# A change to a kernel

A Trainium2 kernel in Tile. Each change is traced through the code before it is run; then its result is given, and at the end why.

## The inputs

From the reference program:

~~~python
D_MODEL = 1024
BATCH = 1
SEQ = 512
DEPTH = 2
GRID_W = 64
CTX_LEN = 256
D_FF = ((8 * D_MODEL // 3 + 255) // 256) * 256
HALF_STEP = 0.5
N_MOD = 9
RMS_EPS = 1e-6
NEG_INF = -1e30
CONV_CH = D_MODEL // 4
CONV_K = 3
POOL_CH = D_MODEL // 4
POOL_WINDOWS = (2, 4, 8, 16)
POOL_GROUP = POOL_CH // 4
NA_HEAD_DIM = 64
NA_CH = D_MODEL // 2
NA_HEADS = NA_CH // NA_HEAD_DIM
NA_KH_MAX = 8
NA_KW = 16
NA_QC = 16
NA_KB = NA_QC + NA_KW - 1
D_MIX = CONV_CH + POOL_CH + NA_CH
OFF_B = CONV_CH
OFF_C = 2 * CONV_CH
OFF_P = 3 * CONV_CH
OFF_Q = 3 * CONV_CH + POOL_CH
OFF_K = OFF_Q + NA_CH
OFF_V = OFF_K + NA_CH
D_IN = OFF_V + NA_CH
kernel_name = 'hybrid_conv_pool_neighbourhood_macaron_dit'
_drawn_inputs = setup_inputs
def setup_inputs(seed: int = 0) -> dict:
    key = jax.random.key(seed)
    ks = jax.random.split(key, 16)
    f32 = jnp.float32
    nrm = lambda k, shape, s: jax.random.normal(k, shape, f32) * s
    return {
        'x': nrm(ks[0], (BATCH, SEQ, D_MODEL), 1.0),
        'c': nrm(ks[1], (BATCH, D_MODEL), 1.0),
        'ctx': nrm(ks[2], (BATCH, CTX_LEN, D_MODEL), 1.0),
        'c_ctx': nrm(ks[3], (D_MODEL,), 1.0),
        'w_mod': nrm(ks[4], (DEPTH, D_MODEL, N_MOD * D_MODEL), 0.5 * D_MODEL ** -0.5),
        'b_mod': nrm(ks[5], (DEPTH, N_MOD * D_MODEL), 0.01),
        'norm_g': 1.0 + nrm(ks[6], (DEPTH, 3, D_MODEL), 0.02),
        'ffn_w_in': nrm(ks[7], (DEPTH, 2, D_MODEL, 2 * D_FF), D_MODEL ** -0.5),
        'ffn_w_out': nrm(ks[8], (DEPTH, 2, D_FF, D_MODEL), D_FF ** -0.5),
        'w_in': nrm(ks[9], (DEPTH, D_MODEL, D_IN), D_MODEL ** -0.5),
        'conv_w': nrm(ks[10], (DEPTH, CONV_K, CONV_CH), CONV_K ** -0.5),
        'pool_w': nrm(ks[11], (DEPTH, len(POOL_WINDOWS), POOL_GROUP, POOL_GROUP), POOL_GROUP ** -0.5),
        'pool_scale': 1.0 + nrm(ks[12], (DEPTH, POOL_CH), 0.1),
        'rpb': nrm(ks[13], (DEPTH, NA_HEADS, 2 * NA_KH_MAX - 1, 2 * NA_KW - 1), 0.1),
        'w_out': nrm(ks[14], (DEPTH, D_MIX, D_MODEL), D_MIX ** -0.5),
        'final_g': 1.0 + nrm(ks[15], (D_MODEL,), 0.02),
    }
def setup_inputs(seed=0):
    import zlib
    import numpy as np
    out = dict(_drawn_inputs(seed))
    spreads = {}
    factors = {'b_mod': 3.664, 'norm_g': 4.777, 'pool_scale': 10.053, 'rpb': 55.624, 'final_g': 8.216}
    for name, (base, spread) in spreads.items():
        noise = np.random.default_rng([zlib.crc32(name.encode()), seed]).standard_normal(out[name].shape)
        drawn = base * np.exp(spread * noise) if base else spread * noise
        out[name] = __import__('jax').numpy.asarray(drawn.astype(out[name].dtype))
    for name, factor in factors.items():
        out[name] = (out[name] * factor).astype(out[name].dtype)
    return out
~~~

## The kernel

This version passes the check below. Parts that the changes do not touch are left out, as marked.

~~~python
import heapq
import numpy as np
import concourse.bass as bass
from concourse import mybir
F32 = mybir.dt.float32
F32R = mybir.dt.float32r
AF = mybir.ActivationFunctionType
OP = mybir.AluOpType
AX = mybir.AxisListType
PSUM = bass.MemoryType.PSUM
DRAM = bass.MemoryType.DRAM
P = 128
D = 1024
KT = 8
NX = 512
NCTX = 256
T = NX + NCTX
NF = 22
DEPTH = 2
EPS = 1e-6
CHUNKS = [[0, 1]] + [list(range(2 + 4 * i, 6 + 4 * i)) for i in range(5)]
UNIT = 1024
FFN_UNITS = 66
MIX_UNITS = 20
LAYER_UNITS = 2 * FFN_UNITS + MIX_UNITS + 8
MIX_TILES = [None, 8, 12, 4, 0, 9, 13, 2, 6, None, 10, 14, 5, 1, 11, 15, 3, 7]
X, C = (0, 512, 0), (512, 256, 1)
XA, XB = (0, 256, 0), (256, 256, 0)
C_C, C_B, C_G, C_FG, C_CW, C_PS, C_PW = 0, 16, 160, 208, 216, 228, 232
NPAR = 232 + 512
K_ID, K_MASK, K_INV, K_EDGE = 0, 128, 224, 226
NCONST = 226 + 32
def flat(ap):
    return ap.rearrange("p a c -> p (a c)")
class Builder:
    NSTG, NHL, NG, NWM = 4, 6, 6, 3
    def __init__(self, tc, nc, ins, out):
        self.tc, self.nc, self.ins, self.out = tc, nc, ins, out
        self.cnt = 0
        self.t = self.base = 0.0
        self.events = []
        self.busy = False
        self.ready = set()
        self.sqs = {}
        self.sq_rest = None
        self.mod_done = set()
    def nm(self, s):
        self.cnt += 1
        return f"{s}_{self.cnt}"
    def bank(self):
        return self.psum.tile([P, 512], F32, tag="b", name=self.nm("b"))
    def tmp(self):
        return self.work.tile([P, 512], F32, tag="tmp", name=self.nm("tmp"))
    def small(self, n):
        return self.pers.tile([P, n], F32, tag="small", bufs=16, name=self.nm("sm"))
    def mixt(self, shape, tag, bufs, dt=F32):
        return self.mix.tile(shape, dt, tag=tag, bufs=bufs, name=self.nm(tag))
    def defer(self, us, fn, tag=None):
        self.cnt += 1
        heapq.heappush(self.events, (max(self.t, self.base) + us, self.cnt, tag, fn))
    def take(self, e):
        self.busy, busy = True, self.busy
        self.base, base = e[0], self.base
        e[3]()
        self.base, self.busy = base, busy
    def adv(self, cols):
        self.t += cols / 2400.0
        while not self.busy and self.events and self.events[0][0] <= self.t:
            self.take(heapq.heappop(self.events))
    def flush(self, until, *tags):
        while not until():
            e = min(x for x in self.events if x[2] in tags)
            self.events.remove(e)
            heapq.heapify(self.events)
            self.take(e)
    def flush_tag(self, tag, *more):
        self.flush(lambda: all(e[2] != tag for e in self.events), tag, *more)
    def flush_all(self):
        while self.events:
            self.take(heapq.heappop(self.events))
    def init_stream(self):
        order = []
        for l in range(DEPTH):
            b = l * LAYER_UNITS
            order += range(b, b + FFN_UNITS + MIX_UNITS)
            wo = list(range(b + FFN_UNITS + MIX_UNITS, b + FFN_UNITS + MIX_UNITS + 8))
            order += wo + wo
            order += range(b + FFN_UNITS + MIX_UNITS + 8, b + LAYER_UNITS)
        self.order = order
        self.w_dma = self.w_split = self.w_used = self.w_base = 0
        self.w_limit = 4
        self.stg, self.hl, self.w_low = {}, {}, {}
    def w_load(self, upto):
        while self.w_dma < min(upto, len(self.order)):
            t = self.pers.tile([P, UNIT], F32, tag="stg", bufs=self.NSTG, name=self.nm("stg"))
            self.nc.sync.dma_start(t, self.ins["w"][self.order[self.w_dma]])
            self.stg[self.w_dma] = t
            self.w_dma += 1
    def w_prep(self, upto):
        while self.w_split < min(upto, self.w_limit, len(self.order)):
            u = self.w_split
            self.w_load(u + 1)
            t = self.pers.tile([P, 2, 8, P], F32R, tag="hl", bufs=self.NHL, name=self.nm("hl"))
            self.nc.scalar.copy(flat(t[:, 0]), self.stg[u])
            self.hl[u] = self.w_low[u] = t
            self.w_split += 1
            self.defer(1.2, lambda u=u: self.w_rest(u), "low")
    def w_rest(self, u):
        if u in self.w_low:
            t = self.w_low.pop(u)
            self.nc.vector.tensor_tensor(flat(t[:, 1]), self.stg.pop(u), flat(t[:, 0]).bitcast(F32), OP.subtract)
            self.defer(1.0, lambda: self.w_load(u + 1 + self.NSTG), "load")
    def w_next(self, more=False):
        if not more:
            self.w_base = self.w_used
        u = self.w_used
        self.w_prep(max(self.w_base + self.NHL - 1, u + 1))
        for i in sorted(self.w_low):
            if i <= u:
                self.w_rest(i)
        self.w_used += 1
        return self.hl.pop(u)
    def w_free(self):
        self.w_base += 1
        self.w_prep(self.w_base + self.NHL - 1)
    def mm(self, w, b, xs, first, last):
        mm = self.nc.tensor.matmul
        whi, wlo = w[:, 0, b, :], w[:, 1, b, :]
        for o, hi, lo in xs:
            mm(o, whi, hi, start=first, stop=False)
            mm(o, whi, lo, start=False, stop=False)
        for o, hi, lo in xs:
            mm(o, wlo, hi, start=False, stop=last)
        self.adv(3 * sum(x[1].shape[-1] for x in xs))
    def mm3(self, o, a, b, first=True, last=True):
        mm = self.nc.tensor.matmul
        mm(o, a[0], b[0], start=first, stop=False)
        mm(o, a[0], b[1], start=False, stop=False)
        mm(o, a[1], b[0], start=False, stop=last)
        n = 1
        for d in b[0].shape[1:]:
            n *= d
        self.adv(3 * n)
    def transposes(self, ps, srcs):
        for i, a in enumerate(srcs):
            self.nc.tensor.transpose(ps[:, i * P:(i + 1) * P], a, self.ident)
        self.adv(260 * len(srcs))
    def split(self, hi, lo, src, wait=1.0, tag="split", after=None):
        self.nc.scalar.copy(hi, src)
        def low():
            self.nc.vector.tensor_tensor(lo, src, hi.bitcast(F32), OP.subtract)
            if after is not None:
                after()
        self.defer(wait, low, tag)
    def mod_put(self, l, c0, n, v, src):
        nc = self.nc
        dst = self.M[l][:, v, c0:c0 + n]
        b = C_B + l * 72 + c0
        slot = c0 // 8
        nc.vector.tensor_tensor(dst, src, self.par[:, b:b + n], OP.add)
        if slot % 3 == 1:
            g = C_G + (l * 3 + slot // 3) * 8 + c0 % 8
            nc.vector.scalar_tensor_tensor(out=dst, in0=dst, scalar=1.0, in1=self.par[:, g:g + n], op0=OP.add, op1=OP.mult)
        elif slot in (2, 8):
            nc.vector.tensor_scalar(dst, dst, 0.5, None, OP.mult)
        self.mod_done.add((l, c0))
    def mod_add(self, acc, k, src):
        for v in range(2):
            sc = self.sc[:, 2 * k + v: 2 * k + v + 1]
            if k == 0:
                self.nc.vector.tensor_scalar(acc[:, v], src, sc, None, OP.mult)
            else:
                self.nc.vector.scalar_tensor_tensor(out=acc[:, v], in0=src, scalar=sc, in1=acc[:, v], op0=OP.mult, op1=OP.add)
    def mod_fold(self, l, c0, n, acc):
        for v in range(2):
            ps = self.bank()
            self.transposes(ps, [acc[:, v, b * P:(b + 1) * P] for b in range(n)])
            r = self.small(4)[:, :n]
            self.nc.vector.tensor_reduce(r, ps[:, :n * P].rearrange("p (b c) -> p b c", b=n), axis=AX.X, op=OP.add)
            self.mod_put(l, c0, n, v, r)
    def mod_acc(self, n):
        return self.wm_pool.tile([P, 2, n * P], F32, tag="acc", bufs=1, name=self.nm("acc"))
    def mod_load(self, l, cb, kh):
        t = self.wm_pool.tile([P, 4, 512], F32, tag="wm", bufs=self.NWM, name=self.nm("wm"))
        self.nc.sync.dma_start(t, self.ins["wm"][l, cb, kh])
        return t
    def mod_chain(self, blocks, first=0, wait=8.0):
# ... lines 188 to 190 left out
        def block(i, w):
# ... lines 192 to 195 left out
            def add(k):
                self.mod_add(acc, k, w[k // 4][:, k % 4, :])
                if k == 4 and more:
                    nxt[0] = self.mod_load(*blocks[i + 1], 0)
            def fold():
                self.mod_fold(l, cb * 4, 4, acc)
                if more:
                    nxt[1] = self.mod_load(*blocks[i + 1], 1)
                    w2 = dict(nxt)
                    self.defer(1.0, lambda: block(i + 1, w2), "mod")
            for k in range(KT):
                self.defer(k * step, lambda k=k: add(k), "mod")
            self.defer(KT * step + 3.0, fold, "mod")
        w = {kh: self.mod_load(*blocks[0], kh) for kh in range(2)}
        self.defer(wait, lambda: block(0, w), "mod")
    def mcol(self, l, v, slot, k):
        self.flush(lambda: any((l, slot * 8 + k - j) in self.mod_done for j in range(k % 4 + 1)), "mod")
        return self.M[l][:, v, slot * 8 + k: slot * 8 + k + 1]
    def sq_add(self, st, k):
# ... lines 215 to 217 left out
        if k == 0:
            a = self.sqs[st] = self.work.tile([P, 512], F32, tag="sqs", bufs=2, name=self.nm("sqs"))
            nc.scalar.activation(a[:, :n], xs, AF.Square)
            return
        a = self.sqs[st]
        sq = self.tmp()
        nc.scalar.activation(sq[:, :n], xs, AF.Square)
        self.sq_flush()
        self.sq_rest = lambda: nc.vector.tensor_tensor(a[:, :n], a[:, :n], sq[:, :n], OP.add)
    def sq_flush(self):
        if self.sq_rest is not None:
            self.sq_rest()
            self.sq_rest = None
    def rstd(self, st):
        nc = self.nc
        nb = st[1] // P
        self.sq_flush()
        a = self.sqs.pop(st)
        ps = self.bank()
        self.transposes(ps, [a[:, b * P:(b + 1) * P] for b in range(nb)])
# ... lines 238 to 247 left out
    def spread(self, st, r):
        bc = self.bank()
        self.transposes(bc, [r[:, b:b + 1].broadcast_to([P, P]) for b in range(st[1] // P)])
        return bc
    def norm_tile(self, l, i, st, bc, k):
        nc = self.nc
        c0, n, v = st
        a, sh = self.mcol(l, v, 3 * i + 1, k), self.mcol(l, v, 3 * i, k)
        t, hf = self.tmp()[:, :n], self.tmp()[:, :n]
        hi, lo = self.hhi[k][:, c0:c0 + n], self.hlo[k][:, c0:c0 + n]
        nc.vector.tensor_tensor(t, self.x[k][:, c0:c0 + n], bc[:, :n], OP.mult)
        nc.scalar.activation(hi, t, AF.Identity, bias=sh, scale=a)
        nc.gpsimd.tensor_scalar(hf, t, a, sh, OP.mult, OP.add)
        def rest():
            nc.vector.tensor_tensor(lo, hf, hi.bitcast(F32), OP.subtract)
            self.ready.add((st, k))
        return rest
    def with_rstd(self, st, then, wait):
        tag = ("norm", st)
        def first():
            r = self.rstd(st)
            self.defer(2.3, lambda: then(self.spread(st, r)), tag)
        self.defer(wait, first, tag)
    def norm(self, l, i, st, wait):
        self.ready -= {(st, k) for k in range(KT)}
        tag = ("norm", st)
        def tiles(bc, k, rest):
            more = self.norm_tile(l, i, st, bc, k) if k < KT else None
            if rest is not None:
                rest()
            if k < KT:
                self.defer(1.3 * st[1] / 512 if k else 0.0, lambda: tiles(bc, k + 1, more), tag)
        self.with_rstd(st, lambda bc: tiles(bc, 0, None), wait)
    def h(self, st, k):
        self.flush(lambda: (st, k) in self.ready, ("norm", st))
        c = slice(st[0], st[0] + st[1])
        return self.hhi[k][:, c], self.hlo[k][:, c]
    def gemm_group(self, st, tiles, ks, wof, src):
        ps = {t: self.bank()[:, :st[1]] for t in tiles}
        for ki, k in enumerate(ks):
            hi, lo = src(k)
            for t in tiles:
                w, b = wof(t, k)
                self.mm(w, b, [(ps[t], hi, lo)], ki == 0, ki == len(ks) - 1)
        return ps
    def gemm_last(self, l, slot, streams, ks, wget, src, then, skip=0, free=0):
        for si, st in enumerate(streams):
            for gr in ((0, 1, 2, 3), (4,), (5,), (6,), (7,)) if si == 0 else ((n,) for n in range(8)):
                if si == 0 and gr[0] < skip:
                    continue
                ps = self.gemm_group(st, gr, ks, wget(gr), lambda k: src(st, k))
                for n in gr:
                    self.x_update(l, slot, st, n, ps[n])
                    self.sq_add(st, n)
                if free and si == len(streams) - 1 and gr[-1] % free == free - 1:
                    self.w_free()
            then(st, self.W1 if si == 0 else self.W2)
    def x_update(self, l, slot, st, n, ps):
        c0, w, v = st
        xs = self.x[n][:, c0:c0 + w]
        self.nc.vector.scalar_tensor_tensor(out=xs, in0=ps, scalar=self.mcol(l, v, slot, n), in1=xs, op0=OP.mult, op1=OP.add)
    def gate(self, f, a_ps, b_ps, c0, n):
        nc = self.nc
        s = self.tmp()[:, :n]
        g = self.g[f]
        hi, lo = g[:, 0, c0:c0 + n], g[:, 1, c0:c0 + n]
        nc.scalar.activation(s, a_ps, AF.Silu)
        def prod():
            nc.vector.tensor_tensor(s, s, b_ps, OP.mult)
            self.defer(0.7, high, "gate")
        def high():
            nc.scalar.copy(hi, s)
            self.defer(0.7, low, "gate")
        def low():
            nc.vector.tensor_tensor(lo, s, hi.bitcast(F32), OP.subtract)
            self.g_cols[f] += n
        self.defer(0.6, prod, "gate")
    def joined(self, streams):
        return (X, C if C in streams else None)
    def ffn_in(self, f, streams):
        wa, wb = self.w_next(), self.w_next(True)
        _, part = self.joined(streams)
        bx = [self.bank() for _ in range(2)]
        bc = self.bank() if part else None
        for w, wt in enumerate((wa, wb)):
            for k in range(KT):
                xs = [(bx[w], self.hhi[k][:, :512], self.hlo[k][:, :512])]
                if part:
                    xs.append((bc[:, w * 256:(w + 1) * 256], self.hhi[k][:, 512:], self.hlo[k][:, 512:]))
                self.mm(wt, k, xs, k == 0, k == KT - 1)
        self.gate(f, bx[0], bx[1], 0, 512)
        if part:
            self.gate(f, bc[:, :256], bc[:, 256:], 512, 256)
    def ffn_in_first(self, fs, streams):
        ws = {}
        for f in fs:
            for w in (0, 1):
                ws[(f, w)] = self.w_next(len(ws) > 0)
        for st in streams:
            ps = self.gemm_group(st, list(ws), range(KT), lambda t, k: (ws[t], k), lambda k: self.h(st, k))
            for f in fs:
                self.gate(f, ps[(f, 0)], ps[(f, 1)], st[0], st[1])
    def ffn_out(self, l, slot, fs, streams, then=None):
# ... lines 351 to 353 left out
        def wof(n, f):
            if n // npu == len(ws):
                ws.append(self.w_next(then is not None and len(ws) > 0))
            return ws[n // npu], (n % npu) * len(fs) + fs.index(f)
        def src(st, f):
            self.flush(lambda: self.g_cols[f] == total, "gate")
            c = slice(st[0], st[0] + st[1])
            return self.g[f][:, 0, c], self.g[f][:, 1, c]
        if then is not None:
            self.gemm_last(l, slot, streams, fs, lambda gr: wof, src, then, free=npu)
            return
        full, part = self.joined(streams)
        for n in range(8):
            bx = self.bank()
            if part and n % 2 == 0:
                bc = self.bank()
            for fi, f in enumerate(fs):
                w, b = wof(n, f)
                xs = [(bx, *src(full, f))]
                if part:
                    xs.append((bc[:, n % 2 * 256:n % 2 * 256 + 256], *src(part, f)))
                self.mm(w, b, xs, fi == 0, fi == len(fs) - 1)
            self.x_update(l, slot, full, n, bx)
# ... lines 377 to 379 left out
    def ffn(self, l, s, streams, mods, then, start=None):
        slot = 2 if s == 0 else 8
        self.g, self.g_cols = {}, dict.fromkeys(range(NF), 0)
        name = f"{l}{s}"
        with self.tc.tile_pool(name="wm" + name, bufs=1, reuse_waits="tile") as self.wm_pool, \
                self.tc.tile_pool(name="g" + name, bufs=1, reuse_waits="tile") as self.gpool:
            if start is not None:
                start()
            else:
                self.mod_chain(mods)
            pending = None
            for ci, fs in enumerate(CHUNKS):
                for f in fs:
                    self.g[f] = self.gpool.tile([P, 2, T], F32R, tag="g", bufs=self.NG, name=self.nm("g"))
                if ci == 0:
                    self.ffn_in_first(fs, streams)
                else:
                    for i, f in enumerate(fs):
                        self.ffn_in(f, streams)
                        if i == (1 if start is not None and ci == 1 else 0):
                            self.ffn_out(l, slot, pending, streams)
                pending = fs
            self.flush_tag("mod")
            self.ffn_out(l, slot, pending, streams, then)
    def project(self, w, streams, step=None):
        pieces = [(st, self.bank()[:, :st[1]]) for st in streams]
        for k in range(KT):
            self.mm(w, k, [(ps, *self.h(st, k)) for st, ps in pieces], k == 0, k == KT - 1)
            if step is not None:
                step(k)
        return pieces
    def values(self, half, w, tiles):
        nc = self.nc
        st = X if tiles[0] < 4 else C
        bs = [self.bank()[:, :256] for _ in tiles]
        for k in range(KT):
            self.h(st, k)
            wt = w[k // 4]
            ws = [flat(wt[:, i])[:, k % 4 * 256:k % 4 * 256 + 256] for i in range(2)]
            for t, o in zip(tiles, bs):
                c = slice(t * P, t * P + P)
                self.mm3(o, (self.hhi[k][:, c], self.hlo[k][:, c]), ws, k == 0, k == KT - 1)
        for b in range(0, len(tiles), 2):
            sb = self.tmp()
            for i in range(2):
                nc.scalar.copy(sb[:, i * 256:(i + 1) * 256], bs[b + i])
            rows = self.vd[tiles[b] * P:(tiles[b] + 2) * P, half * 256:(half + 1) * 256]
            nc.scalar.dma_start(rows.rearrange("(t p) n -> p t n", p=P), sb.rearrange("p (t n) -> p t n", t=2))
    def values_load(self, g):
        nc = self.nc
        vf = self.mixt([P, 10, P], "vf", 1)
        cols = slice(g * P, (g + 1) * P)
        rc = self.vd[0:512, cols].rearrange("(r c) n -> r c n", c=64)
        def load():
            for j in range(4):
                c = (0, 8, 24, 32)[j]
                for rg in range(2):
                    nc.scalar.dma_start(vf[:, 2 * j + rg, :], rc[4 * rg:4 * rg + 4, c:c + 32, :])
            nc.scalar.dma_start(vf[:, 8:10, :], self.vd[512:768, cols].rearrange("(t p) n -> p t n", p=P))
        self.defer(4.0 if g % 2 == 0 else 0.0, load, "attend")
        return vf
    def tables(self, l, g):
        es = []
        src = self.rpbd[l]
        for h in range(2):
            e = self.mixt([P, 512], "E", 2)
            ap = bass.AP(tensor=src.tensor, offset=src.offset + (2 * g + h) * 24 * 1024 + 7 * 64 + 15,
                         ap=[[1024 - 64, 8], [1024 - 1, 16], [1, 496]])
            self.nc.sync.dma_start(e[:, :496], ap)
            es.append(e.rearrange("p (r c) -> p r c", r=8))
        return es
    def qk(self, which, w, streams, dst):
        sc = 0.125 if which == "q" else 1.0
        for st, ps in self.project(w, streams):
            c = slice(st[0], st[0] + st[1])
            hi, lo = dst[0][:, c], dst[1][:, c]
            if which == "q":
                q = self.tmp()[:, :st[1]]
                if st is X:
                    self.nc.scalar.activation(q.rearrange("p (j r c) -> p r j c", j=4, r=8), ps.rearrange("p (r j c) -> p r j c", r=8, j=4),
                                              AF.Copy, scale=sc)
                else:
                    self.nc.scalar.activation(q, ps, AF.Copy, scale=sc)
                ps = q
            self.split(hi, lo, ps, tag="qk")
    def attend(self, l, g, kinds, step, vf, E):
        nc = self.nc
        q, k = self.q, self.k
        items = [(kind, h) for kind in kinds for h in range(2)]
        st, pts = {}, {}
        vhl = []
        def load_v():
            vhl.append(self.mixt([P, 2, 10, P], "vhl", 1, F32R))
            self.split(vhl[0][:, 0], vhl[0][:, 1], vf, 1.5, "attend")
        def scores(i):
            kind, h = items[i]
            r = slice(64 * h, 64 * h + 64)
            s = self.bank()
            if kind < 4:
                b0 = (0, 8, 24, 32)[kind]
                parts = [(lambda t: t[r, P * kind:P * kind + P],
                          lambda t: t[r, 0:512].rearrange("p (r c) -> p r c", c=64)[:, :, b0:b0 + 32]),
                         (lambda t: t[r, P * kind:P * kind + P], lambda t: t[r, 512:768])]
            else:
                parts = [(lambda t, u=u: t[r, 512 + u * P:512 + (u + 1) * P], lambda t: t[r, 512:768]) for u in range(2)]
            for j, (qf, kf) in enumerate(parts):
                self.mm3(s[:, j * 256:(j + 1) * 256], [qf(t) for t in q], [kf(t) for t in k])
            st[i] = s
        def soft(i):
            kind, h = items[i]
            s = st[i]
            p = self.mixt([P, 512], "p", self.NPB)
            m, nm, sm = self.small(2), self.small(2), self.small(2)
            if kind < 4:
                bt = self.mixt([P, 8, 32], "bt", 2)
                o, mk = (16, 8, 8, 0)[kind], (0, 1, 1, 2)[kind]
                mask = self.con[:, K_MASK + 32 * mk:K_MASK + 32 * mk + 32].unsqueeze(1).broadcast_to([P, 8, 32])
                nc.gpsimd.tensor_tensor(bt, E[h][:, :, o:o + 32], mask, OP.add)
                sl = p[:, 0:256]
                nc.vector.tensor_reduce(m[:, 1:2], s[:, 256:512], axis=AX.X, op=OP.max)
                nc.vector.tensor_tensor_reduce(out=sl, in0=s[:, 0:256], in1=flat(bt), scale=1.0,
                                               scalar=m[:, 1:2], op0=OP.add, op1=OP.max, accum_out=m[:, 0:1])
                nc.vector.tensor_scalar(nm[:, 0:1], m[:, 0:1], -1.0, None, OP.mult)
                nc.scalar.activation(p[:, 0:256], sl, AF.Exp, bias=nm[:, 0:1], accum_out=sm[:, 0:1])
                nc.scalar.activation(p[:, 256:512], s[:, 256:512], AF.Exp, bias=nm[:, 0:1], accum_out=sm[:, 1:2])
            else:
                nc.vector.tensor_reduce(nm, s.rearrange("p (u c) -> p u c", u=2), axis=AX.X, op=OP.max, negate=True)
                for u in range(2):
                    c = slice(u * 256, (u + 1) * 256)
                    nc.scalar.activation(p[:, c], s[:, c], AF.Exp, bias=nm[:, u:u + 1], accum_out=sm[:, u:u + 1])
            st[i] = (p, sm)
        def scale(i):
            kind, h = items[i]
            p, sm = st[i]
            m = self.small(2)
            if kind < 4:
                nc.vector.tensor_tensor(m[:, 1:2], sm[:, 0:1], sm[:, 1:2], OP.add)
                nc.vector.reciprocal(m[:, 0:1], m[:, 1:2])
                nc.vector.tensor_scalar(p, p, m[:, 0:1], None, OP.mult)
            else:
                nc.vector.reciprocal(m, sm)
                for u in range(2):
                    c = slice(u * 256, (u + 1) * 256)
                    nc.vector.tensor_scalar(p[:, c], p[:, c], m[:, u:u + 1], None, OP.mult)
            st[i] = p
        def flip(i):
            kind, h = items[i]
            p = st.pop(i)
            ps = self.bank()
            self.transposes(ps, [p[:, c * P:(c + 1) * P] for c in range(4)])
            if h == 0:
                pts[i // 2] = self.mixt([P, 2, 4, 2, P], "pt", 2, F32R)
            pt = pts[i // 2]
            if kind < 4:
                src = ps.rearrange("p (c n) -> p c n", c=4)
                hi, lo = pt[:, 0, :, h, :], pt[:, 1, :, h, :]
            else:
                src = ps.rearrange("p (u c n) -> p c u n", u=2, c=2)
                v = pt.rearrange("p s (c hh) u n -> p s c hh u n", c=2)
                hi, lo = v[:, 0, :, h], v[:, 1, :, h]
            self.defer(0.5, lambda: self.split(hi, lo, src, 0.8, "attend"), "attend")
        def apply(j):
            kind = items[2 * j][0]
            pt = pts.pop(j)
            o = self.bank()
            v = vhl[0]
            y = self.y_tile(4 + g)
            if kind < 4:
                for c in range(4):
                    t = 2 * kind + c if c < 2 else 6 + c
                    self.mm3(o[:, :256], (v[:, 0, t], v[:, 1, t]), [flat(pt[:, i, c]) for i in range(2)], c == 0, c == 3)
                for h in range(2):
                    r = slice(64 * h, 64 * h + 64)
                    nc.scalar.copy(y[r, 0:512].rearrange("p (r c) -> p r c", c=64)[:, :, 16 * kind:16 * kind + 16],
                                   o[r, h * P:(h + 1) * P].rearrange("p (r c) -> p r c", c=16))
            else:
                pv = pt.rearrange("p s (c hh) u n -> p s c (hh u n)", c=2)
                for c in range(2):
                    self.mm3(o, (v[:, 0, 8 + c], v[:, 1, 8 + c]), [pv[:, i, c] for i in range(2)], c == 0, c == 1)
                for h in range(2):
                    r = slice(64 * h, 64 * h + 64)
                    nc.scalar.copy(y[r, 512:768], o[r, h * 256:(h + 1) * 256])
        def begin(i):
            scores(i)
            self.defer(0.7, lambda: soft(i), "attend")
            self.defer(self.L1, lambda: scale(i), "attend")
            self.defer(self.L2, lambda: fold(i), "attend")
        def fold(i):
            flip(i)
            if i % 2 == 1:
                self.defer(self.L3, lambda: apply(i // 2), "attend")
        self.defer(self.LV if g % 2 == 0 else 0.0, load_v, "attend")
        for i in range(len(items)):
            self.defer(0.5 + i * step, lambda i=i: begin(i), "scores")
    def conv_in(self, streams):
        nc = self.nc
        z = self.mixt([P, 772], "z", 2)
        for c in (0, 513, 770):
            nc.vector.memset(z[:, c:c + 1], 0.0)
        for st, ps in self.project(self.w_next(), streams):
            p = 1 if st is X else 514
            nc.scalar.copy(z[:, p:p + st[1]], ps)
        for st, ps in self.project(self.w_next(), streams):
            p = 1 if st is X else 514
            nc.vector.tensor_tensor(z[:, p:p + st[1]], z[:, p:p + st[1]], ps, OP.mult)
        self.z = z
    def conv_out(self, l, j, streams):
        nc = self.nc
        z = self.z
        cw = [self.par[:, C_CW + (l * 2 + j) * 3 + i:C_CW + (l * 2 + j) * 3 + i + 1] for i in range(3)]
        n = 769 if len(streams) == 2 else 512
        u = self.mixt([P, 772], "z", 2)
        nc.vector.tensor_scalar(u[:, 1:1 + n], z[:, 1:1 + n], cw[1], None, OP.mult)
        for i in (0, 2):
            nc.vector.scalar_tensor_tensor(out=u[:, 1:1 + n], in0=z[:, i:i + n], scalar=cw[i], in1=u[:, 1:1 + n], op0=OP.mult, op1=OP.add)
        for st, ps in self.project(self.w_next(), streams):
            p = 1 if st is X else 514
            nc.vector.tensor_tensor(self.y_tile(j)[:, st[0]:st[0] + st[1]], u[:, p:p + st[1]], ps, OP.mult)
    def pool(self, l, j, streams, step=None):
# ... lines 599 to 603 left out
        def begin(st, ps):
            c0, n, _ = st
            W = n + 24
            a, b = (self.mixt([P, 544], "pl", 2) for _ in range(2))
            v = self.tmp()[:, :n]
            nc.vector.memset(a[:, 0:12], 0.0)
            nc.vector.memset(a[:, 12 + n:W], 0.0)
            nc.scalar.copy(a[:, 12:12 + n], ps)
            nc.scalar.copy(v, ps)
            tt, tc = nc.vector.tensor_tensor, nc.vector.tensor_copy
            lower, upper = slice(0, 64), slice(64, 128)
            steps = [lambda: tt(b[:, 1:W], a[:, 0:W - 1], a[:, 1:W], OP.add)]
            d = 1
            if j == 1:
                steps += [lambda: tt(a[:, 2:W - 1], b[:, 1:W - 2], b[:, 3:W], OP.add),
                          lambda: tt(b[:, 4:W - 3], a[:, 2:W - 5], a[:, 6:W - 1], OP.add)]
                d = 4
            def ends():
                tt(a[:, 12:20], a[:, 12:20], edge[:, 0:8], OP.mult)
                tt(a[:, 4 + n:12 + n], a[:, 4 + n:12 + n], edge[:, 8:16], OP.mult)
            def less():
                nc.vector.scalar_tensor_tensor(out=v, in0=a[:, 12:12 + n], scalar=inv, in1=v, op0=OP.mult, op1=OP.subtract)
            def last():
                o = self.bank()
                nc.tensor.matmul(o[:, :n], pw, v, start=True, stop=True)
                self.adv(4 * n)
                nc.scalar.activation(self.y_tile(2 + j)[:, c0:c0 + n], o[:, :n], AF.Copy, scale=psc)
            steps += [lambda: tc(a[lower, 12:12 + n], b[lower, 12:12 + n]),
                      lambda: tt(a[upper, 12:12 + n], b[upper, 12 - d:12 - d + n], b[upper, 12 + d:12 + d + n], OP.add),
                      ends, less]
            for i, f in enumerate(steps):
                self.defer(1.2 + i * 1.2, f, "pool")
            self.defer(2.5 + len(steps) * 1.2, last, "pool")
        for i, (st, ps) in enumerate(self.project(self.w_next(), streams, step)):
            self.defer(0.3 + 12.0 * i, lambda st=st, ps=ps: begin(st, ps), "pool")
    def mixing(self, l, want):
        nc = self.nc
        both = len(want) == 2
        step = self.STEP[0 if both else 1]
        kinds = [0, 1, 2, 3, 4] if both else [0, 1, 2, 3]
        cols = T if both else NX
        self.vd = self.dram.tile([T, 512], F32, tag="vd", name=self.nm("vd"))
        qt = lambda n: [self.mixt([P, T], f"{n}{i}", 1, F32R) for i in range(2)]
        vf = {}
        for g in range(4):
            if g == 0:
                wv = [self.w_next(), self.w_next(True)]
                self.values(0, wv, (0, 1, 2, 3))
                E = self.tables(l, 0)
                self.q, self.k = qt("q"), qt("k")
                wq, wk = self.w_next(True), self.w_next(True)
                self.qk("q", wq, [X], self.q)
                self.qk("k", wk, [X], self.k)
                self.values(0, wv, (4, 5))
                vf[0] = self.values_load(0)
                if both:
                    self.qk("q", wq, [C], self.q)
                self.qk("k", wk, [C], self.k)
                self.y = {}
                for i, k in enumerate((4, 0, 5, 6, 2, 7, 1, 3)):
                    self.defer(i * 3.0, lambda k=k: self.park(k, cols), "park")
                self.flush_tag("qk")
            else:
                if g == 2:
                    wv = [self.w_next(), self.w_next(True)]
                    self.values(1, wv, (0, 1, 2, 3))
                    self.values(1, wv, (4, 5))
                w = self.w_next()
                pieces = []
                self.flush_tag("scores", "attend")
                E = self.tables(l, g)
                vf[g] = self.values_load(g)
                q, k = qt("q"), qt("k")
                self.qk("q", w, want, q)
                self.qk("k", self.w_next(), [X, C], k)
                self.flush_tag("qk")
                self.flush_tag("attend")
                self.q, self.k = q, k
            self.attend(l, g, kinds, step, vf[g], E)
            if g % 2 == 0:
                self.conv_in(want)
            else:
                self.conv_out(l, g // 2, want)
                self.pool(l, g // 2, want, self.y_step(cols) if g == 3 else None)
    def park(self, k, cols):
        self.nc.sync.dma_start(self.xd[k, :, :cols], self.x[k][:, :cols])
        self.y[k] = self.xy.tile([P, T], F32, tag="xy", name=self.nm("y"))
    def y_tile(self, k):
        self.flush(lambda: k in self.y, "park")
        return self.y[k]
    def y_split(self, k):
        nc = self.nc
        cols = self.y_cols
        self.split(self.hhi[k][:, :cols], self.hlo[k][:, :cols], self.y[k][:, :cols], 1.0, ("y", k))
        x = self.xy.tile([P, T], F32, tag="xy", name=self.nm("x"))
        self.xs[k] = x
        self.defer(3.0, lambda: nc.sync.dma_start(x[:, :cols], self.xd[k, :, :cols]), "x")
    def y_step(self, cols):
        self.y_cols, self.xs = cols, {}
        def step(k):
            if k in (0, 1, 4, 5, 6):
                self.defer(1.0, lambda: self.y_split(k), ("y", k))
        return step
    def mix_out(self, l, streams, then):
        ws = {}
        def wget(gr):
            for n in gr:
                ws[n] = self.w_next(n > gr[0])
            return lambda n, k: (ws[n], k)
        def y(st, k):
            if k not in self.xs and k in (2, 3, 7):
                if k == 7:
                    self.flush_tag("scores", "attend")
                self.flush_tag("attend" if k == 7 else "pool")
                self.y_split(k)
            self.flush_tag(("y", k))
            c = slice(st[0], st[0] + st[1])
            return self.hhi[k][:, c], self.hlo[k][:, c]
        st = streams[0]
        ps = self.gemm_group(st, (0, 1, 2, 3), [0, 1, 4, 5, 6, 2, 3, 7], wget((0, 1, 2, 3)), lambda k: y(st, k))
# ... lines 724 to 728 left out
        self.gemm_last(l, 5, streams, range(KT), wget, y, then, skip=4)
    def start(self):
        nc = self.nc
        w = {}
        def load(*idx):
            for i in idx:
                w[i] = self.wm_pool.tile([P, 8, 256], F32, tag="wm", bufs=self.NWM, name=self.nm("wm"))
                nc.sync.dma_start(w[i], self.ins["wm0"][i])
        def products(i):
            ps = self.bank()
            for k in range(KT):
                nc.tensor.matmul(ps[:2, :256], self.sc[:, 2 * k: 2 * k + 2], w[i][:, k, :], start=(k == 0), stop=(k == KT - 1))
            return ps
        def columns(c0, ps):
            row = self.tmp()
            nc.scalar.copy(row[:2, :256], ps[:2, :256])
            pc = self.bank()
            for b in range(2):
                nc.tensor.transpose(pc[:, 2 * b: 2 * b + 2], row[:2, b * P:(b + 1) * P], self.ident[:2, :2])
            for v in range(2):
                self.mod_put(0, c0, 2, v, pc[:, v:4:2])
        def tiles(st, ks):
            rest = None
            for k in ks:
                more = self.norm_tile(0, 0, st, bc[st], k)
                if rest is not None:
                    rest()
                rest = more
            rest()
# ... lines 758 to 762 left out
        ps = [products(0), products(1)]
# ... lines 764 to 774 left out
        def group(g):
            acc = self.mod_acc(2)
            for kk in range(KT):
                self.mod_add(acc, kk, w[2 * g][:, kk, :])
            ps = products(2 * g + 1)
            load(*((5, 6), (7,), ())[g - 1])
            columns(8 + 2 * g, ps)
            self.mod_fold(0, 2 * g, 2, acc)
            tiles(X, (2 * g, 2 * g + 1))
        def context():
            self.w_limit = len(self.order)
            self.w_prep(6)
            for k in range(KT):
                self.sq_add(C, k)
            bc[C] = self.spread(C, self.rstd(C))
            tiles(C, range(KT))
# ... lines 791 to 794 left out
    def build(self):
        tc, nc = self.tc, self.nc
        self.NPB, self.L1, self.L2, self.L3, self.LV = 3, 3.5, 6.0, 4.0, 12.0
        self.W1, self.W2 = 1.5, 8.0
        self.STEP = (4.0, 3.6)
        self.mod_step = 1.5
        with tc.tile_pool(name="psum", bufs=8, space=PSUM, reuse_waits="tile") as self.psum, \
                tc.tile_pool(name="dram", bufs=1, space=DRAM) as self.dram, \
                tc.tile_pool(name="pers", bufs=1) as self.pers, \
                tc.tile_pool(name="xy", bufs=8) as self.xy, \
                tc.tile_pool(name="work", bufs=5, reuse_waits="tile") as self.work, \
                tc.manual_schedule():
            pers = self.pers
            self.par = pers.tile([P, NPAR], F32, name="par")
            self.con = pers.tile([P, NCONST], F32, name="con")
# ... lines 810 to 812 left out
            self.sc = pers.tile([P, 16], F32, name="sc")
            nc.scalar.activation(self.sc, self.par[:, C_C:C_C + 16], AF.Silu)
            self.M = [pers.tile([P, 2, 72], F32, name=f"M{l}") for l in range(DEPTH)]
            self.hhi = [pers.tile([P, T], F32R, name=f"hhi{k}") for k in range(KT)]
            self.hlo = [pers.tile([P, T], F32R, name=f"hlo{k}") for k in range(KT)]
            self.rpbd = [self.dram.tile([8, 24, 1024], F32, name=f"rpbd{l}") for l in range(DEPTH)]
            self.xd = self.dram.tile([KT, P, T], F32, name="xd")
            self.x = [self.xy.tile([P, T], F32, tag="xy", name=self.nm("x")) for _ in range(KT)]
            self.init_stream()
            for l in range(DEPTH):
# ... lines 823 to 828 left out
                with tc.tile_pool(name=f"mix{l}", bufs=1, reuse_waits="tile") as self.mix:
# ... lines 830 to 834 left out
    def finish(self, st, wait):
        nc = self.nc
        c0, n, _ = st
        def last(bc):
            for k in range(KT):
                o = self.tmp()[:, :n]
                fg = self.par[:, C_FG + k:C_FG + k + 1]
                nc.vector.scalar_tensor_tensor(out=o, in0=self.x[k][:, c0:c0 + n], scalar=fg, in1=bc[:, :n], op0=OP.mult, op1=OP.mult)
                nc.sync.dma_start(self.out[k, :, c0:c0 + n], o)
        self.with_rstd(st, last, wait)
def _weights(ffn_w_in, ffn_w_out, w_in, w_out):
    units = []
    def ffn(l, s):
# ... lines 848 to 850 left out
        def outs(fs):
            c = b[fs].transpose(1, 2, 0, 3).reshape(P, -1, UNIT)
            units.extend(c[:, i] for i in range(c.shape[1]))
        for ci, fs in enumerate(CHUNKS):
            for i, f in enumerate(fs):
                units.extend(a[f])
                if i == (1 if l == s == 0 and ci == 1 else 0) and pend is not None:
                    outs(pend)
            pend = fs
        outs(pend)
    for l in range(DEPTH):
# ... lines 862 to 864 left out
        for t in MIX_TILES:
            if t is None:
                vs = w[:, :, 16 + 2 * v:18 + 2 * v].reshape(2, 4, P, 2 * P).transpose(0, 2, 1, 3).reshape(2, P, UNIT)
                units.extend(vs)
                v += 1
            else:
                units.append(w[:, :, t].transpose(1, 0, 2).reshape(P, UNIT))
        w = w_out[l].reshape(KT, P, 8, P)
        for n in range(8):
            units.append(w[:, :, n].transpose(1, 0, 2).reshape(P, UNIT))
        ffn(l, 1)
    return np.stack(units)
def _columns(a):
    return np.ascontiguousarray(a.reshape(-1, P).T)
def _params(c, c_ctx, b_mod, norm_g, final_g, conv_w, pool_scale, pool_w):
# ... lines 880 to 888 left out
    for l in range(DEPTH):
        for g in range(4):
            r = slice(64 * (g % 2), 64 * (g % 2) + 64)
            pw[r, l * 2 + g // 2, r] = pool_w[l, g]
    par[:, C_PW:C_PW + 512] = pw.reshape(P, 512)
    return par
def _constants():
# ... lines 896 to 898 left out
    i = np.arange(32)[None, :]
    for m, lo in enumerate((np.maximum(qc - 8, 0), qc, np.minimum(qc + 8, 16))):
        con[:, K_MASK + 32 * m:K_MASK + 32 * m + 32] = np.where((i >= lo) & (i < lo + 16), 0.0, -1e30)
    for j in range(2):
        for half in range(2):
# ... lines 904 to 911 left out
def kernel(x, c, ctx, c_ctx, w_mod, b_mod, norm_g, ffn_w_in, ffn_w_out, w_in, conv_w, pool_w, pool_scale, rpb, w_out, final_g):
# ... lines 913 to 931 left out
    for n, a in host.items():
        a = np.ascontiguousarray(a)
        arrays[f"in_{n}_dram"] = a
        ins[n] = nc.dram_tensor(f"in_{n}_dram", a.shape, mybir.dt.from_np(a.dtype), kind="ExternalInput").ap()
    out = nc.dram_tensor("out_0_dram", (KT, P, NX), F32, kind="ExternalOutput").ap()
# ... lines 937 to 941 left out
~~~

## The check

Each version is built for the chip and then run in the instruction-level simulator with its race detector on. The run must end, and the outputs must be finite and agree with the reference within bounds. A version can fail by a data race, a semaphore race, a deadlock, NaN or inf, wrong values, a read of memory that it has not written, or a refusal by the build. The simulator fills memory that was never written with NaN and refuses most reads of bytes that still belong to an earlier tile. Tile gives a tile its slot at its first write; tiles of one tag take their slots in the order in which the code first writes them, while other ready work may be reordered; a deadlock over slots is found when the kernel is built.

## Change 1, to the kernel above

~~~diff
--- before.py
+++ after.py
@@ -448,42 +448,66 @@
             self.nc.sync.dma_start(e[:, :496], ap)
             es.append(e.rearrange("p (r c) -> p r c", r=8))
         return es
-    def qk(self, which, w, streams, dst):
-        sc = 0.125 if which == "q" else 1.0
+    def qk_tiles(self):
+        self.q = [self.mixt([P, T], f"q{h}", 1, F32R) for h in range(2)]
+        self.kh = [self.mixt([P, T], f"kh{h}", 1, F32R) for h in range(2)]
+        self.kl = [self.mixt([P, T], f"kl{h}", 1, F32R) for h in range(2)]
+        for h in range(2):
+            r = slice(64 - 64 * h, 128 - 64 * h)
+            self.nc.vector.memset(self.kl[h][r, :].bitcast(F32), 0.0)
+    def qk(self, which, w, streams):
+        nc = self.nc
+        halves = (slice(0, 64), slice(64, 128))
+        def query(q, c):
+            for h in range(2):
+                nc.scalar.copy(self.q[h][halves[h], c], q[halves[h]])
+            def low():
+                for h in range(2):
+                    r = halves[h]
+                    nc.vector.tensor_tensor(self.q[h][halves[1 - h], c], q[r], self.q[h][r, c].bitcast(F32), OP.subtract)
+            self.defer(1.0, low, "qk")
+        def key(ps, c):
+            for h in range(2):
+                nc.scalar.copy(self.kh[h][halves[h], c], ps[halves[h]])
+            def low():
+                for h in range(2):
+                    r = halves[h]
+                    nc.vector.tensor_tensor(self.kl[h][r, c], ps[r], self.kh[h][r, c].bitcast(F32), OP.subtract)
+                for h in range(2):
+                    nc.gpsimd.tensor_copy(self.kh[h][halves[1 - h], c], self.kh[h][halves[h], c])
+            self.defer(1.0, low, "qk")
         for st, ps in self.project(w, streams):
             c = slice(st[0], st[0] + st[1])
-            hi, lo = dst[0][:, c], dst[1][:, c]
-            if which == "q":
-                q = self.tmp()[:, :st[1]]
-                if st is X:
-                    self.nc.scalar.activation(q.rearrange("p (j r c) -> p r j c", j=4, r=8), ps.rearrange("p (r j c) -> p r j c", r=8, j=4),
-                                              AF.Copy, scale=sc)
-                else:
-                    self.nc.scalar.activation(q, ps, AF.Copy, scale=sc)
-                ps = q
-            self.split(hi, lo, ps, tag="qk")
+            if which == "k":
+                key(ps, c)
+                continue
+            q = self.tmp()[:, :st[1]]
+            if st is X:
+                nc.scalar.activation(q.rearrange("p (j r c) -> p r j c", j=4, r=8), ps.rearrange("p (r j c) -> p r j c", r=8, j=4),
+                                     AF.Copy, scale=0.125)
+            else:
+                nc.scalar.activation(q, ps, AF.Copy, scale=0.125)
+            query(q, c)
     def attend(self, l, g, kinds, step, vf, E):
         nc = self.nc
-        q, k = self.q, self.k
+        q, kh, kl = self.q, self.kh, self.kl
         items = [(kind, h) for kind in kinds for h in range(2)]
         st, pts = {}, {}
-        vhl = []
-        def load_v():
-            vhl.append(self.mixt([P, 2, 10, P], "vhl", 1, F32R))
-            self.split(vhl[0][:, 0], vhl[0][:, 1], vf, 1.5, "attend")
         def scores(i):
             kind, h = items[i]
-            r = slice(64 * h, 64 * h + 64)
             s = self.bank()
             if kind < 4:
                 b0 = (0, 8, 24, 32)[kind]
-                parts = [(lambda t: t[r, P * kind:P * kind + P],
-                          lambda t: t[r, 0:512].rearrange("p (r c) -> p r c", c=64)[:, :, b0:b0 + 32]),
-                         (lambda t: t[r, P * kind:P * kind + P], lambda t: t[r, 512:768])]
-            else:
-                parts = [(lambda t, u=u: t[r, 512 + u * P:512 + (u + 1) * P], lambda t: t[r, 512:768]) for u in range(2)]
-            for j, (qf, kf) in enumerate(parts):
-                self.mm3(s[:, j * 256:(j + 1) * 256], [qf(t) for t in q], [kf(t) for t in k])
+                qs = [q[h][:, P * kind:P * kind + P]] * 2
+                ks = [lambda t: t[:, 0:512].rearrange("p (r c) -> p r c", c=64)[:, :, b0:b0 + 32], lambda t: t[:, 512:768]]
+            else:
+                qs = [q[h][:, 512 + u * P:512 + (u + 1) * P] for u in range(2)]
+                ks = [lambda t: t[:, 512:768]] * 2
+            for j in range(2):
+                o = s[:, j * 256:(j + 1) * 256]
+                nc.tensor.matmul(o, qs[j], ks[j](kh[h]), start=True, stop=False)
+                nc.tensor.matmul(o, qs[j], ks[j](kl[h]), start=False, stop=True)
+            self.adv(1024)
             st[i] = s
         def soft(i):
             kind, h = items[i]
@@ -527,38 +551,34 @@
             p = st.pop(i)
             ps = self.bank()
             self.transposes(ps, [p[:, c * P:(c + 1) * P] for c in range(4)])
+            pt = pts[i] = self.mixt([P, 512], "pt", 3)
+            if kind < 4:
+                src, dst = ps, pt
+            else:
+                src = ps.rearrange("p (u c n) -> p c u n", u=2, c=2)
+                dst = pt.rearrange("p (c u n) -> p c u n", u=2, c=2)
             if h == 0:
-                pts[i // 2] = self.mixt([P, 2, 4, 2, P], "pt", 2, F32R)
-            pt = pts[i // 2]
-            if kind < 4:
-                src = ps.rearrange("p (c n) -> p c n", c=4)
-                hi, lo = pt[:, 0, :, h, :], pt[:, 1, :, h, :]
-            else:
-                src = ps.rearrange("p (u c n) -> p c u n", u=2, c=2)
-                v = pt.rearrange("p s (c hh) u n -> p s c hh u n", c=2)
-                hi, lo = v[:, 0, :, h], v[:, 1, :, h]
-            self.defer(0.5, lambda: self.split(hi, lo, src, 0.8, "attend"), "attend")
+                self.defer(0.5, lambda: nc.scalar.copy(dst, src), "attend")
+            else:
+                self.defer(0.5, lambda: nc.vector.tensor_copy(dst, src), "attend")
         def apply(j):
             kind = items[2 * j][0]
-            pt = pts.pop(j)
+            pt = [pts.pop(2 * j + h) for h in range(2)]
             o = self.bank()
-            v = vhl[0]
             y = self.y_tile(4 + g)
+            n = 4 if kind < 4 else 2
+            w = 512 // n
+            for h in range(2):
+                r = slice(64 * h, 64 * h + 64)
+                for c in range(n):
+                    t = (2 * kind + c if c < 2 else 6 + c) if kind < 4 else 8 + c
+                    nc.tensor.matmul(o[r, :w], vf[:, t, r], pt[h][:, c * w:(c + 1) * w], start=c == 0, stop=c == n - 1)
+            self.adv(2600)
             if kind < 4:
-                for c in range(4):
-                    t = 2 * kind + c if c < 2 else 6 + c
-                    self.mm3(o[:, :256], (v[:, 0, t], v[:, 1, t]), [flat(pt[:, i, c]) for i in range(2)], c == 0, c == 3)
-                for h in range(2):
-                    r = slice(64 * h, 64 * h + 64)
-                    nc.scalar.copy(y[r, 0:512].rearrange("p (r c) -> p r c", c=64)[:, :, 16 * kind:16 * kind + 16],
-                                   o[r, h * P:(h + 1) * P].rearrange("p (r c) -> p r c", c=16))
-            else:
-                pv = pt.rearrange("p s (c hh) u n -> p s c (hh u n)", c=2)
-                for c in range(2):
-                    self.mm3(o, (v[:, 0, 8 + c], v[:, 1, 8 + c]), [pv[:, i, c] for i in range(2)], c == 0, c == 1)
-                for h in range(2):
-                    r = slice(64 * h, 64 * h + 64)
-                    nc.scalar.copy(y[r, 512:768], o[r, h * 256:(h + 1) * 256])
+                nc.scalar.copy(y[:, 0:512].rearrange("p (r c) -> p r c", c=64)[:, :, 16 * kind:16 * kind + 16],
+                               o[:, :P].rearrange("p (r c) -> p r c", c=16))
+            else:
+                nc.scalar.copy(y[:, 512:768], o[:, :256])
         def begin(i):
             scores(i)
             self.defer(0.7, lambda: soft(i), "attend")
@@ -568,7 +588,6 @@
             flip(i)
             if i % 2 == 1:
                 self.defer(self.L3, lambda: apply(i // 2), "attend")
-        self.defer(self.LV if g % 2 == 0 else 0.0, load_v, "attend")
         for i in range(len(items)):
             self.defer(0.5 + i * step, lambda i=i: begin(i), "scores")
     def conv_in(self, streams):
@@ -643,22 +662,21 @@
         kinds = [0, 1, 2, 3, 4] if both else [0, 1, 2, 3]
         cols = T if both else NX
         self.vd = self.dram.tile([T, 512], F32, tag="vd", name=self.nm("vd"))
-        qt = lambda n: [self.mixt([P, T], f"{n}{i}", 1, F32R) for i in range(2)]
+        self.qk_tiles()
         vf = {}
         for g in range(4):
             if g == 0:
                 wv = [self.w_next(), self.w_next(True)]
                 self.values(0, wv, (0, 1, 2, 3))
                 E = self.tables(l, 0)
-                self.q, self.k = qt("q"), qt("k")
                 wq, wk = self.w_next(True), self.w_next(True)
-                self.qk("q", wq, [X], self.q)
-                self.qk("k", wk, [X], self.k)
+                self.qk("q", wq, [X])
+                self.qk("k", wk, [X])
                 self.values(0, wv, (4, 5))
                 vf[0] = self.values_load(0)
                 if both:
-                    self.qk("q", wq, [C], self.q)
-                self.qk("k", wk, [C], self.k)
+                    self.qk("q", wq, [C])
+                self.qk("k", wk, [C])
                 self.y = {}
                 for i, k in enumerate((4, 0, 5, 6, 2, 7, 1, 3)):
                     self.defer(i * 3.0, lambda k=k: self.park(k, cols), "park")
@@ -673,12 +691,10 @@
                 self.flush_tag("scores", "attend")
                 E = self.tables(l, g)
                 vf[g] = self.values_load(g)
-                q, k = qt("q"), qt("k")
-                self.qk("q", w, want, q)
-                self.qk("k", self.w_next(), [X, C], k)
+                self.qk("q", w, want)
+                self.qk("k", self.w_next(), [X, C])
                 self.flush_tag("qk")
                 self.flush_tag("attend")
-                self.q, self.k = q, k
             self.attend(l, g, kinds, step, vf[g], E)
             if g % 2 == 0:
                 self.conv_in(want)
~~~

### Trace

1. The diff, in order.
 - `qk_tiles` is new: tags `q0,q1,kh0,kh1,kl0,kl1`, each `[P, 768]` F32R with bufs 1, and a memset of the unused half of each `kl[h]`.
 - `qk` loses `dst`. `query` writes the high and low parts of q into opposite halves of `q[h]`. `key` writes `kh[h]` and `kl[h]`, and a gpsimd copy doubles the high part.
 - `attend` drops `load_v` and the tag `vhl`; `scores` becomes two full 128-row matmuls per 256 columns.
 - `flip` makes one `pt` `[P, 512]` F32 per item, bufs 3, filled by scalar (h=0) or vector (h=1).
 - `apply` multiplies `vf` itself (F32) into `o[r, :w]` and copies to y once.
 - The deferral of `load_v` is removed. `mixing` calls `qk_tiles` once and no longer makes new q and k tiles per group. `values_load` is untouched: `vf = self.mixt([P, 10, P], "vf", 1)`.

2. Algebra of `scores`. For h=0, `q[0]` holds qhi in rows 0..63 and qlo in rows 64..127. `kh[0]` holds khi in both halves; `kl[0]` holds klo in rows 0..63 and zero in rows 64..127. The sum is qhi·khi + qlo·khi + qhi·klo, the same three products as `mm3`. h=1 mirrors this: `r = slice(0, 64)` is zeroed, and klo goes into 64..127. The values agree.

3. Is every byte of the six tiles written before a read? In group 0 with `both`, the X and C columns of q and k are written and `flush_tag("qk")` runs every `low`. Without `both`, q columns 512..767 stay unwritten, but kinds 0..3 read only `P*kind` up to 512. The memset spans all 768 columns. Later groups rewrite only `halves[h]` of `kl`, so the zeros persist. Closed.

4. Does a `qk` of the next group overwrite q or k before old scores read them? `flush_tag("scores", "attend")` comes before both `qk` calls, so every old scores matmul is already traced. Tile orders the later writes behind those reads. Closed.

5. Operand legality. The `low` subtractions have two SBUF inputs on the same start partition, with only the output moved by 64. For keys, one input is PSUM and one SBUF. The gpsimd copy is SBUF to SBUF, never PSUM. It moves data across halves; the Trainium skill's pages on the engine do not forbid differing start partitions, and state no rule for this move either. The memset through `bitcast(F32)` feeds an F32R matmul; the Trainium skill does not say whether a builder check objects, so this stays a small risk.

6. PSUM in `apply`: h=0 writes partitions 0..63, h=1 writes 64..127 of one bank, each with its own `start`. The Trainium skill ("PSUM — Partial Sum Buffer") says `first_mm` clears the bank only on the quadrants written, so the h=1 start leaves quadrants 0 and 1 alone. Each h finishes its chain anyway. Columns: n=4, w=128 for kind<4; n=2, w=256 for kind 4. For kind 4 `pt` is laid out (c u n), so slice `c*256` holds both u for c. Both match the y copies.

7. Space: the six tiles take 18432 bytes against 12288 before; `vhl` frees 10240, and `pt` goes from 16384 to 6144. The total falls.

8. `pt` slots: bufs 3. Item 2j waits for its pair before apply: flips at L2 and apply L3=4.0 after the odd flip. With step 4.0, item i+1 flips about 4 after item i, and apply of the pair comes about 4 after that, where item i+2 also flips. At most three are live (2j, 2j+1, 2j+2). `p` is unaffected. This fits on nominal times.

9. `vf` lifetimes. Before the change, `load_v` was the only reader of `vf`, and it ran early in group g's attention. Now `apply` reads `vf[:, t, r]`, so the last reader is the last `apply` of the group. When does the next group's tile get its first write? In group 1, in order: `self.flush_tag("scores", "attend")`, `tables`, `vf[g] = self.values_load(g)`, then `qk` twice, and only afterwards `self.flush_tag("attend")`.

10. What remains after the first flush, in group 0 with ten items? The loop in `flush` stops once no event is tagged `scores`. The last such event is `begin(9)`: it runs `scores(9)`, then defers soft at max(t, base)+0.7, scale at +3.5, fold at +6.0. Since it was the last `scores` event, these three are still in the heap, and `apply(4)` does not exist yet; it is pushed by `fold(9)` at +4.0 more.

11. When does the new load run? For g=1, `self.defer(4.0 if g % 2 == 0 else 0.0, load, "attend")` gives 0.0, so its time is the present t. The pending fold lies at least 6.0 after a time not earlier than that t. `qk("q", ...)` enters `project`, whose first `mm` calls `adv(3*768)`, about 0.96 µs; `busy` is false, so `load` is popped. It traces nine `nc.scalar.dma_start` writes into the new `vf` tile. `fold(9)` and `apply(4)` are traced later, during the projections or in the `attend` flush.

12. Does bufs 1 allow this? The first DMA is the new tile's first write and needs the only `vf` slot. That slot belongs to group 0's tile until its last accessor, the matmuls of `apply(4)`, which come later in the written order. The pools run under `tc.manual_schedule()`. The DMA stands on the scalar queue; behind it stand scalar instructions that `apply(4)` depends on: the Exp of `soft(9)` and the `nc.scalar.copy(dst, src)` results feeding `pt`. Item 9's `soft` sits at least 0.7 minus elapsed advances from the load's time; even if it slipped ahead, the `kh`/`q` copies and item 8's or 9's later pieces still follow, and the old `vf` reads themselves are after the write in order. So the load waits for the reads and the reads wait behind the load.

13. Could another group escape? For g=2 the load is at +4.0 and comes after the two `values` calls, so group 2 may escape. For g=3 it is 0.0 again. Group 1 meets the cycle first. Could a scheduler free to lift the applies above the load avoid it? The load has no data tie to them, so only a scheduler that reorders would; the manual schedule speaks against that.

14. Weighing: the arithmetic, PSUM bits, zero halves and space hold. The `vf` tag keeps one slot while its readers moved past the next tile's first write, already in group 1. The forecast is a slot deadlock found at build. The unsettled builder check on the memset's dtype comes second.

Verdict before the run: it deadlocks (chance of passing: 8 in 100).

### Result

The version deadlocked.

~~~text
DeadlockException: Deadlock detected!
Tile vf_1264_5962 (needed by I-5974, InstDMACopy from kernel.py::437) is waiting for a slot of tag 'vf' of pool 'mix0' (bufs=1); all of that tag's slots are held by vf_1079_5470.
Tile stg_1280_6068 (needed by I-6069, InstDMACopy from kernel.py::96) is waiting for a slot of tag 'stg' of pool 'pers' (bufs=4); all of that tag's slots are held by stg_1131_5600, stg_1132_5602, stg_1169_5720, stg_1270_5995.
If the tiles on a line above must be live at the same time, raise bufs= for their tag or give some of them another tag.
  line 953, in kernel: with tile.TileContext(nc) as tc:
~~~

## Trying a fix

Steps 9 to 12 found this fault: I-5974 waits for the only `vf` slot in mix0, held by vf_1079_5470, whose readers now include the late `apply` matmuls. The stg_1280_6068 line likely follows from that stall. The repair tried here is to supply a second `vf` slot.

~~~diff
--- before.py
+++ after.py
@@ -428,5 +428,5 @@
     def values_load(self, g):
         nc = self.nc
-        vf = self.mixt([P, 10, P], "vf", 1)
+        vf = self.mixt([P, 10, P], "vf", 2)
         cols = slice(g * P, (g + 1) * P)
         rc = self.vd[0:512, cols].rearrange("(r c) n -> r c n", c=64)
~~~

Two slots close the wait: group 1 loads into the free one, and group 2 loads only after group 1's `attend` flush has traced the last `apply` of group 0. The added 5120 bytes stay below the 14336 that the change released. Remaining risks are the three `pt` slots, the F32 memset of an F32R tile and copies across partition halves, none reached by a full run yet. They leave a modest doubt. Chance of passing: 85 in 100.

The patched version passed the check.

The run confirms that a second `vf` slot removes the deadlock and that the `pt` slots, the memset and the cross-half copies pass the check; the patched version was not run on a chip. The patch cures the fault for the check and keeps the whole change, at 5120 more bytes per partition. Flushing `attend` before `values_load` is another place to mend, not run here, and would trace the last items before the projections instead of among them.

## Why change 1 failed

The rule that decides the case is the stated one for slots: a tile takes its slot at its first write, so with one slot the earlier tile's last use must be able to finish without anything that is ordered behind that write.

Before the change `load_v` protected these lines. It was the reader of `vf` and copied it into `vhl` early in the group's attention, so that the old tile was free long before the next group's `load`.

On a chip. The build stops while the instructions are being ordered, so no program exists and nothing reaches a chip.

The trace in hindsight. The forecast was right, by the real cause; steps 9 to 12 decided it.

In step 12's fallback, "the `kh`/`q` copies and item 8's or 9's later pieces still follow", the direct tie is in the second half: the new `kh` and `q` copies are not themselves inputs of the old `apply`. The Exp of `soft(9)` is one, by way of `p` and `pt`, and it is due later than a `load` deferred by 0.0.

Step 13's doubt about a scheduler that lifts the applies is settled by the deadlock. The memset doubt of steps 5 and 14 and the gpsimd copy of step 5 are settled as far as the check goes: the patched version leaves both and passes. Step 8 rested on nominal times, and the pass bears its three slots out.

To carry over. When a change removes an early copy and lets late consumers read the loaded tile itself, find the new last reader and compare its place in the traced order with the first write of the tag's next tile, deferred events included, against `bufs`.
